# Reworked kernel tail: final RMSNorm and output stores of the four token blocks, with the last expert's sum split between TensorE and VectorE

A Trainium2 kernel in raw Bass, reviewed for correctness before it was run.

## The reference

~~~python
import jax, jax.numpy as jnp
from jax import lax
import numpy as np
D_MODEL = 2048
BATCH = 1
SEQ = 512
DEPTH = 1
GLA_HEADS = 4
GLA_KEY_WIDTH = D_MODEL // 2
GLA_VAL_WIDTH = D_MODEL
GLA_DK = GLA_KEY_WIDTH // GLA_HEADS
GLA_DV = GLA_VAL_WIDTH // GLA_HEADS
GLA_GATE_RANK = 16
GLA_GATE_NORMALIZER = 16.0
GLA_CHUNK = 64
CONV_CHANNELS = D_MODEL
CONV_KERNEL = 31
PEER_HEADS = 8
PEER_N_KEYS = 128
PEER_N_EXPERTS = PEER_N_KEYS * PEER_N_KEYS
PEER_DKEY = 256
PEER_HALF = PEER_DKEY // 2
PEER_TOPK = 16
PEER_TOKEN_BLOCK = 128
EPS = 1e-6
IN_SIZES = (GLA_KEY_WIDTH, GLA_KEY_WIDTH, GLA_VAL_WIDTH, GLA_VAL_WIDTH,
            GLA_GATE_RANK, GLA_GATE_RANK, 2 * CONV_CHANNELS, D_MODEL, D_MODEL)
IN_WIDTH = 2 * GLA_KEY_WIDTH + 2 * GLA_VAL_WIDTH + 2 * GLA_GATE_RANK + 2 * CONV_CHANNELS + 2 * D_MODEL
kernel_name = "hybrid_gla_conformer_peer_encoder"
def _rmsnorm(x, g):
    xf = x.astype(jnp.float32)
    y = xf * lax.rsqrt(jnp.mean(xf * xf, axis=-1, keepdims=True) + EPS)
    return (y * g.astype(jnp.float32)).astype(x.dtype)
def _layernorm(x, g, b):
    xf = x.astype(jnp.float32)
    mu = jnp.mean(xf, axis=-1, keepdims=True)
    xc = xf - mu
    y = xc * lax.rsqrt(jnp.mean(xc * xc, axis=-1, keepdims=True) + EPS)
    return (y * g.astype(jnp.float32) + b.astype(jnp.float32)).astype(x.dtype)
def _to_heads(t, n_heads):
    B, S, W = t.shape
    return t.reshape(B, S, n_heads, W // n_heads).transpose(0, 2, 1, 3)
def _gla_scan(q, k, v, log_a, strict):
    B, H, S, dk = q.shape
    dv = v.shape[-1]
    nc = S // GLA_CHUNK
    def chunks(t):
        return jnp.moveaxis(t.reshape(B, H, nc, GLA_CHUNK, t.shape[-1]), 2, 0)
    mask = jnp.tril(jnp.ones((GLA_CHUNK, GLA_CHUNK), bool), -1 if strict else 0)[:, :, None]
    def step(state, inp):
        qc, kc, vc, gc = inp
        b = jnp.cumsum(gc.astype(jnp.float32), axis=2)
        inter = jnp.einsum('bhid,bhde->bhie', qc * jnp.exp(b), state)
        diff = b[:, :, :, None, :] - b[:, :, None, :, :]
        decay = jnp.where(mask, jnp.exp(jnp.where(mask, diff, 0.0)), 0.0)
        scores = jnp.einsum('bhid,bhjd,bhijd->bhij', qc, kc, decay)
        intra = jnp.einsum('bhij,bhje->bhie', scores, vc)
        b_last = b[:, :, -1:, :]
        new_state = (jnp.exp(b_last[:, :, 0, :])[..., None] * state
                     + jnp.einsum('bhjd,bhje->bhde', kc * jnp.exp(b_last - b), vc))
        return new_state, inter + intra
    state0 = jnp.zeros((B, H, dk, dv), jnp.float32)
    _, o = lax.scan(step, state0, (chunks(q), chunks(k), chunks(v), chunks(log_a)))
    return jnp.moveaxis(o, 0, 2).reshape(B, H, S, dv)
def _peer(h, w_q, keys, u_tab, v_tab):
    T, D = h.shape
    def block(hb):
        tb = hb.shape[0]
        q = (hb @ w_q).reshape(tb, PEER_HEADS, 2, PEER_HALF)
        s = jnp.einsum('thcd,hcnd->thcn', q, keys).astype(jnp.float32)
        s_top, i_top = lax.top_k(s, PEER_TOPK)
        cand_s = s_top[:, :, 0, :, None] + s_top[:, :, 1, None, :]
        cand_i = i_top[:, :, 0, :, None] * PEER_N_KEYS + i_top[:, :, 1, None, :]
        cand_s = cand_s.reshape(tb, PEER_HEADS, PEER_TOPK * PEER_TOPK)
        cand_i = cand_i.reshape(tb, PEER_HEADS, PEER_TOPK * PEER_TOPK)
        best_s, best_pos = lax.top_k(cand_s, PEER_TOPK)
        idx = jnp.take_along_axis(cand_i, best_pos, axis=-1)
        gate = jax.nn.softmax(best_s, axis=-1)
        u = jnp.take(u_tab, idx, axis=0)
        act = jax.nn.gelu(jnp.einsum('thkd,td->thk', u, hb).astype(jnp.float32), approximate=False)
        w = (gate * act).astype(hb.dtype)
        return jnp.einsum('thk,thkd->td', w, jnp.take(v_tab, idx, axis=0))
    out = lax.map(block, h.reshape(T // PEER_TOKEN_BLOCK, PEER_TOKEN_BLOCK, D))
    return out.reshape(T, D)
def setup_inputs(seed: int = 0) -> dict:
    key = jax.random.key(seed)
    ks = jax.random.split(key, 24)
    L, D = DEPTH, D_MODEL
    def nrm(k, shape, scale):
        return jax.random.normal(k, shape, jnp.float32) * scale
    return {
        "x": nrm(ks[0], (BATCH, SEQ, D), 1.0),
        "norm1_g": 1.0 + nrm(ks[1], (L, D), 0.02),
        "w_in": nrm(ks[2], (L, D, IN_WIDTH), D ** -0.5),
        "gla_gk_fwd_w": nrm(ks[3], (L, GLA_GATE_RANK, GLA_KEY_WIDTH), GLA_GATE_RANK ** -0.5),
        "gla_gk_fwd_b": nrm(ks[4], (L, GLA_KEY_WIDTH), 0.1),
        "gla_gk_bwd_w": nrm(ks[5], (L, GLA_GATE_RANK, GLA_KEY_WIDTH), GLA_GATE_RANK ** -0.5),
        "gla_gk_bwd_b": nrm(ks[6], (L, GLA_KEY_WIDTH), 0.1),
        "gla_onorm_g": 1.0 + nrm(ks[7], (L, GLA_HEADS, GLA_DV), 0.02),
        "gla_w_o": nrm(ks[8], (L, GLA_VAL_WIDTH, D), GLA_VAL_WIDTH ** -0.5),
        "conv_w": nrm(ks[9], (L, CONV_KERNEL, CONV_CHANNELS), CONV_KERNEL ** -0.5),
        "conv_b": nrm(ks[10], (L, CONV_CHANNELS), 0.01),
        "conv_ln_g": 1.0 + nrm(ks[11], (L, CONV_CHANNELS), 0.02),
        "conv_ln_b": nrm(ks[12], (L, CONV_CHANNELS), 0.01),
        "conv_w_pw2": nrm(ks[13], (L, CONV_CHANNELS, D), CONV_CHANNELS ** -0.5),
        "w_out": nrm(ks[14], (L, D, D), D ** -0.5),
        "norm2_g": 1.0 + nrm(ks[15], (L, D), 0.02),
        "peer_w_q": nrm(ks[16], (L, D, PEER_HEADS * PEER_DKEY), D ** -0.5),
        "peer_keys": nrm(ks[17], (L, PEER_HEADS, 2, PEER_N_KEYS, PEER_HALF), PEER_HALF ** -0.5),
        "peer_u": nrm(ks[18], (L, PEER_N_EXPERTS, D), D ** -0.5),
        "peer_v": nrm(ks[19], (L, PEER_N_EXPERTS, D), PEER_HEADS ** -0.5),
        "final_norm_g": 1.0 + nrm(ks[20], (D,), 0.02),
    }
def reference(x, norm1_g, w_in, gla_gk_fwd_w, gla_gk_fwd_b, gla_gk_bwd_w, gla_gk_bwd_b,
              gla_onorm_g, gla_w_o, conv_w, conv_b, conv_ln_g, conv_ln_b, conv_w_pw2, w_out,
              norm2_g, peer_w_q, peer_keys, peer_u, peer_v, final_norm_g):
    B, S, D = x.shape
    offsets = np.cumsum(IN_SIZES)[:-1].tolist()
    for l in range(DEPTH):
        h = _rmsnorm(x, norm1_g[l])
        proj = h @ w_in[l]
        q, k, v, og, gkf, gkb, glu, ga, gb = jnp.split(proj, offsets, axis=-1)
        qh = _to_heads(q, GLA_HEADS) * (GLA_DK ** -0.5)
        kh = _to_heads(k, GLA_HEADS)
        vh = _to_heads(v, GLA_HEADS)
        log_af = jax.nn.log_sigmoid((gkf @ gla_gk_fwd_w[l] + gla_gk_fwd_b[l]).astype(jnp.float32)) / GLA_GATE_NORMALIZER
        log_ab = jax.nn.log_sigmoid((gkb @ gla_gk_bwd_w[l] + gla_gk_bwd_b[l]).astype(jnp.float32)) / GLA_GATE_NORMALIZER
        o_f = _gla_scan(qh, kh, vh, _to_heads(log_af, GLA_HEADS), False)
        flip = lambda t: jnp.flip(t, axis=2)
        o_b = flip(_gla_scan(flip(qh), flip(kh), flip(vh), flip(_to_heads(log_ab, GLA_HEADS)), True))
        o = (o_f + o_b).transpose(0, 2, 1, 3)
        o = _rmsnorm(o, gla_onorm_g[l])
        o = (o * jax.nn.silu(og.reshape(B, S, GLA_HEADS, GLA_DV))).reshape(B, S, GLA_VAL_WIDTH).astype(x.dtype)
        y_a = o @ gla_w_o[l]
        a_in, a_gate = jnp.split(glu, 2, axis=-1)
        u = a_in * jax.nn.sigmoid(a_gate)
        u = lax.conv_general_dilated(u, conv_w[l][:, None, :], window_strides=(1,),
                                     padding=[(CONV_KERNEL // 2, CONV_KERNEL // 2)],
                                     dimension_numbers=('NWC', 'WIO', 'NWC'),
                                     feature_group_count=CONV_CHANNELS) + conv_b[l]
        u = jax.nn.silu(_layernorm(u, conv_ln_g[l], conv_ln_b[l]))
        y_b = u @ conv_w_pw2[l]
        merged = jax.nn.sigmoid(ga) * y_a + jax.nn.sigmoid(gb) * y_b
        x = x + merged @ w_out[l]
        h2 = _rmsnorm(x, norm2_g[l]).reshape(B * S, D)
        x = x + _peer(h2, peer_w_q[l], peer_keys[l], peer_u[l], peer_v[l]).reshape(B, S, D)
    return _rmsnorm(x, final_norm_g)
_drawn_inputs = setup_inputs
def setup_inputs(seed=0):
    import zlib
    import numpy as np
    out = dict(_drawn_inputs(seed))
    spreads = {}
    factors = {'gla_gk_fwd_b': 3.084,
     'gla_gk_bwd_b': 3.06,
     'gla_onorm_g': 46.358,
     'conv_b': 4.042,
     'conv_ln_g': 40.974,
     'conv_ln_b': 80.518,
     'final_norm_g': 23.715,
     'norm2_g': 15.858}
    for name, (base, spread) in spreads.items():
        noise = np.random.default_rng([zlib.crc32(name.encode()), seed]).standard_normal(out[name].shape)
        drawn = base * np.exp(spread * noise) if base else spread * noise
        out[name] = __import__('jax').numpy.asarray(drawn.astype(out[name].dtype))
    for name, factor in factors.items():
        out[name] = (out[name] * factor).astype(out[name].dtype)
    return out
~~~

## The kernel before

This version passed the check below.

Parts that the change does not touch are left out, as marked.

~~~python
import concourse.bass as bass
from concourse import mybir
from contextlib import ExitStack
import numpy as np
P = 128
F32 = mybir.dt.float32
U32 = mybir.dt.uint32
I32 = mybir.dt.int32
ALU = mybir.AluOpType
ACT = mybir.ActivationFunctionType
AX = mybir.AxisListType
D = 2048
T = 512
KT = D // P
NB = T // P
HEADS = 4
DK = 256
DV = 512
MT = DK // P
RANK = 16
TAPS = 31
PAD = TAPS // 2
EPS = 1e-6
PH = 8
NK = 128
TOP = 16
REF = P // 2
CLAMP = 16.0 * 80.0
LOW = -3.0e38
WQ, WK, WOG, WGLU, WGATE, WGA, WGB = 0, 8, 16, 32, 48, 64, 80
OV, OOG, OGK = 2048, 4096, 6144
R_N1, R_CB, R_LG, R_LB, R_CW = 0, 1, 2, 3, 4
R_GK = R_CW + TAPS
R_N2 = R_GK + 1
ROWS = R_N2 + 1
# ... lines 36 to 38 left out
GL = P + PAD
KEEP = P - PAD
TN = T1 - PAD
TILE = 2048
RING = 4
QUART = KT // 4
HEAD_TILES = 8
# ... lines 46 to 63 left out
UNITS = NB * PH
SIDE = 3 * PH
STEPS = 2 * PH * TOP
SLOTS = 4
TURN_AT = (4, 14, 25, 36, 46, 55, 64, 73, 81)
OG_AT = (4, 7)
IT_AT = (2, 5)
X1_AT = 80
GB_AT = 79
XC_AT, SQUARE_AT = 84, 85
RSTD_AT, ROOT_AT, RECIP_AT = 89, 89, 90
SCALE1_AT, SILU1_AT = 91, 91
PW_AT = 95
# ... lines 77 to 80 left out
FIND_AT = 5
EARLY = {0: 3, 1: 4, 2: 5, 3: 6}
BEHIND_HEAD = {1: 2, 2: 4, 3: 5}
# ... lines 84 to 88 left out
SUMS_FROM = P + 106
COPY_AT = 11
CLOSE_AT, LAST_CLOSE_AT = 0, 1
PARTS_AT = (1, 2, 4, 5, 7, 8, 9, 10)
EXP_AT = 11
GATE_OUT_AT = 12
SCORES_AT = 13
SUMS_AT, ROOTS_AT, SCALE_AT = 9, 12, 14
QUERY_FROM, QUERY_STEP = 4, 4
# ... lines 98 to 117 left out
def hybrid_block(nc, x, x_t, col_rows, w_in, w_v, w_ga, w_gb, w_gk, gk_f_w, gk_b_w, onorm_g, w_o, w_oq, w_pw2, w_pwq, w_out, norm2_g, w_q,
# ... lines 119 to 122 left out
    with ctx:
        def sb(name, shape, dt=F32):
            return ctx.enter_context(nc.sbuf_tensor(name, shape, dt))
        def sem(name):
            return ctx.enter_context(nc.semaphore(name))
# ... lines 128 to 139 left out
        YB = KT * T
        YB = KT * T
        RU, MG = YB, YB + 2 * SLOTS * D
        SG = MG + 4096
# ... lines 144 to 250 left out
        REST = PH - 1
# ... lines 252 to 264 left out
                      onehot=cv[:, 0:REST, 2 * P:4 * P].rearrange("p h (a b) -> p h a b", b=TOP))
        work_1, end = topk_work(SG, 1, cand=view(arena_c, SG + 600, TOP * TOP),
                                cand2=view(arena_c, SG + 856, TOP * TOP),
                                onehot=view(arena_c, SG + 856, 1, TOP, TOP))
        assert end <= SG + 600
        work_2, end = topk_work(SG, NB2, cand=view(arena_c, MG + 512, TOP * TOP),
                                cand2=view(arena_c, MG + 768, TOP * TOP),
                                onehot=view(arena_c, MG + 1024, NB2, TOP, TOP))
        assert end <= SG + 1200
        diag1 = cols[:].rearrange("p k r -> p (k r)")[:, 0:SLOTS * P].rearrange("p (s f) -> p s f", f=P)
        HAD = 16 * STEPS // SLOTS
        def slot_of(n):
            return uv_row[n % SLOTS]
        def landed(n):
            return uv_ready[n % SLOTS], 16 * (n // SLOTS + 1)
        idx_cur2 = view(arena_c, SG + 1760, 2, TOP).bitcast(U32)
        diag = view(arena_h, 2 * D, SLOTS, P)
        act_u2 = view(arena_h, 2 * D + 512, 2, TOP)
        act_g2 = view(arena_h, 2 * D + 544, 2, TOP)
        act_w2 = view(arena_h, 2 * D + 576, 2, TOP)
        gbc_f = view(arena_h, 3 * D, D)
        sq_f = view(arena_c, MG + 2048, KT, P)
        y_last = view(arena_h, 0, D)
        ps = [ctx.enter_context(nc.psum_tensor(f"bank{n}", [P, 512], F32)) for n in range(8)]
        const_step = sem("const_step")
        consts = sem("consts")
        x_in = [sem(f"x_in{b}") for b in range(NB)]
        cols_in = sem("cols_in")
        small_in = sem("small_in")
        gkw_in = sem("gkw_in")
        gbc_in = sem("gbc_in")
        wgk_in = sem("wgk_in")
        wgk_gain = sem("wgk_gain")
        w_in_slot = [sem(f"w_slot{s}") for s in range(RING)]
        w_used = sem("w_used")
        dve_chain = sem("dve_chain")
        sp_passed = sem("sp_passed")
        pool_passed = sem("pool_passed")
        dve_passed = sem("dve_passed")
        n1_sq = sem("n1_sq")
        n1_sum = sem("n1_sum")
        n1_mm = sem("n1_mm")
        n1_ms = sem("n1_ms")
        n1_root = sem("n1_root")
        n1_done = sem("n1_done")
# ... lines 310 to 365 left out
        sm_exp = sem("sm_exp")
        s_free = sem("s_free")
        idx_ready = sem("idx_ready")
        dotted = sem("dotted")
        row_used = sem("row_used")
        act_done = sem("act_done")
        w_ready = sem("w_ready")
        diag1_ready = sem("diag1_ready")
        mix1_free = sem("mix1_free")
        idx2_ready = sem("idx2_ready")
        uv_ready = [sem(f"uv_ready{s}") for s in range(SLOTS)]
        dotted2 = sem("dotted2")
        uv_used = sem("uv_used")
        act2_done = sem("act2_done")
        diag_ready = sem("diag_ready")
        fin_bank = sem("fin_bank")
        fin_part = sem("fin_part")
        fin_sum = sem("fin_sum")
        fin_ms = sem("fin_ms")
        fin_root = sem("fin_root")
        fin_y = sem("fin_y")
        out_done = sem("out_done")
        block = ctx.enter_context(nc.Block())
        x_d = x[0].rearrange("(b p) d -> b p d", p=P)
        out_d = out[0].rearrange("(b p) d -> b p d", p=P)
        def block_of(a, b):
            return a[:, :, bass.ds(b * P, P)]
        def by_tile(a):
            return a.rearrange("p (k j) -> p k j", j=P)
        def slot_all(n):
            return wring[:, (n % RING) * TILE:(n % RING + 1) * TILE]
        def w_tile(n):
            return view(wring, (n % RING) * TILE, KT, P)
        def w_quart(n):
            return view(wring, (n % RING) * TILE, QUART, 512)
        def reached(m, first, count):
            at = m * NB * NB + first
            return reach[:, at:at + (count - 1) * (NB + 1) + 1:NB + 1, :]
        def reach_flat(m, first, count):
            at = m * NB * NB + first
            return reach[:, at:at + count, :].rearrange("p b t -> p (b t)")
        def o_bank(c):
            return ps[(4, 5, 0, 1)[c]]
        @block.sync
        def _(sp):
            sp.dma_start(cols[:], col_rows).then_inc(cols_in, 16)
            sp.dma_start(wgk, w_gk).then_inc(wgk_in, 16)
            for c in range(4):
                sp.dma_start(hT[:, 4 * c:4 * c + 4, :], x_t[:, 4 * c:4 * c + 4, :]).then_inc(x_in[c], 16)
            def load(n, i, per, src):
                hold(sp, w_used, i * per + (n + 1), sp_passed)
                sp.dma_start(slot_all(n), src).then_inc(w_in_slot[n % RING], 16)
            def loads(n, i, per, w, at, count):
                for m in range(count):
# ... lines 420 to 445 left out
                loads(SB_OG1 + 4, j, 8, w_in, j * 2 + (WGATE + 2), 2)
                loads(SB_OG1 + 6, j, 8, w_in, j * 2 + (WGLU + 2), 2)
            with sp.Fori(0, 3) as j:
                for a in range(2):
                    loads(SB_MA1 + 4 * a, j, 12, w_in, j * 4 + (WGA + 2 * a), 2)
                    loads(SB_MA1 + 4 * a + 2, j, 12, w_o, j * 4 + 2 * a, 2)
                loads(SB_MA1 + 8, j, 12, w_in, j * 2 + (WGATE + 10), 2)
                loads(SB_MA1 + 10, j, 12, w_in, j * 2 + (WGLU + 10), 2)
            for a in range(2):
                loads(SB_MA1_LAST + 4 * a, 0, 8, w_in, WGA + 12 + 2 * a, 2)
                loads(SB_MA1_LAST + 4 * a + 2, 0, 8, w_o, 12 + 2 * a, 2)
            row_loads(SB_GB1, w_in, WGB)
            row_loads(SB_PW1, w_pw2, 0)
            row_loads(SB_OUT1, w_out, 0)
            row_loads(SB_WQ1, w_q, 0)
            pair_loads(SB_MA2, w_in, WGA, w_o, 0)
            pair_loads(SB_MB2, w_in, WGB, w_pw2, 0)
            row_loads(SB_OUT2, w_out, 0)
            row_loads(SB_WQ2, w_q, 0)
            for b in range(NB - 1):
                sp.wait_ge(fin_y, b + 1)
                sp.dma_start(by_tile(out_d[b]), block_of(x2, b)).then_inc(out_done, 16)
            for half in range(2):
                part = slice(half * (D // 2), (half + 1) * (D // 2))
                sp.wait_ge(fin_y, NB + 1 + 2 * half)
                sp.dma_start(out_d[NB - 1][:, part], y_last[:, part]).then_inc(out_done, 16)
            sp.wait_ge(out_done, 16 * (NB + 1))
        @block.gpsimd
        def _(pool):
            G = nc.gpsimd
            G.memset(ident[:], 0.0).then_inc(const_step, 1)
            pool.wait_ge(const_step, 1)
            G.affine_select(out=ident[:], in_=ident[:], compare_op=ALU.not_equal, fill=1.0, base=0,
                            pattern=[[-1, P]], channel_multiplier=1).then_inc(consts, 1)
            G.memset(ones_d, 1.0 / D).then_inc(consts, 1)
            G.memset(later, 1.0).then_inc(const_step, 1)
            pool.wait_ge(const_step, 2)
            G.affine_select(out=later, in_=later, compare_op=ALU.is_ge, fill=0.0, base=-1,
                            pattern=[[-1, P]], channel_multiplier=1).then_inc(consts, 1)
            G.memset(reset, 1.0).then_inc(const_step, 1)
            pool.wait_ge(const_step, 3)
            G.memset(reset.rearrange("p (c t) -> p c t", t=P)[:, :, 0:1], 0.0).then_inc(consts, 1)
            G.iota(iota_i, pattern=[[1, TOP]], base=0, channel_multiplier=0).then_inc(const_step, 1)
            pool.wait_ge(const_step, 4)
            G.tensor_copy(iota16[:], iota_i).then_inc(consts, 1)
            for U in range(2 * PH):
                pool.wait_ge(idx_ready, U + 1)
# ... lines 493 to 514 left out
        def _(act):
            A = nc.scalar.activation
            for c in range(4):
                act.wait_ge(x_in[c], 16)
                A(sq_x[:, 4 * c:4 * c + 2, :], hT[:, 4 * c:4 * c + 2, :], ACT.Square).then_inc(n1_sq, 1)
            act.wait_ge(n1_ms, 1)
            A(rstd_x, rstd_x, ACT.Sqrt).then_inc(n1_root, 1)
            act.dma_start(gbc_o, onorm_g.rearrange("a h e -> a (h e)").broadcast_to([P, D])).then_inc(gbc_in, 16)
            with act.Fori(0, HEADS) as h:
                act.dma_start(gkw[0:RANK, :], gk_f_w[0][:, bass.ds(h * DK, DK)]).then_inc(gkw_in, 16)
                act.dma_start(gkw[32:32 + RANK, :], gk_b_w[0][:, bass.ds(h * DK, DK)]).then_inc(gkw_in, 16)
                for n in range(4):
                    act.wait_ge(q_mm, h * 4 + (n + 1))
                    dst = qT[:, n, :] if n < 2 else kT[:, n - 2, :]
                    A(dst, ps[n][:], ACT.Copy, scale=DK ** -0.5 if n < 2 else 1.0).then_inc(q_ev, 1)
                for u in range(4):
                    fwd = u < 2
# ... lines 532 to 534 left out
                    act.wait_ge(z_exp, h * 8 + (2 * u + 1))
                    A(t_abs, t_abs, ACT.Exp, scale=-1.0).then_inc(z_exp, 1)
                    act.wait_ge(z_exp, h * 8 + (2 * u + 2))
                    A(t_abs, t_abs, ACT.Ln, bias=1.0).then_inc(z_ln, 1)
                    act.wait_ge(z_dif, h * 4 + (u + 1))
                    A(t_e, t_d, ACT.Exp, scale=1.0 / 16 if fwd else -1.0 / 16).then_inc(z_dec, 1)
                    A(dec[:, u, 0:3], dif[:, 0:3], ACT.Exp, scale=1.0 / 16).then_inc(z_dec, 1)
                    act.wait_ge(z_dec, h * 12 + (3 * u + 2))
                    A(t_d, t_d, ACT.Exp, scale=-1.0 / 16 if fwd else 1.0 / 16).then_inc(z_dec, 1)
                    act.wait_ge(z_qk, h * 4 + (u + 1))
                for b in range(NB):
                    act.wait_ge(v_mm, h * 4 + (b + 1))
                    A(v_tok[:, b, :], ps[b][:], ACT.Copy).then_inc(v_ev, 1)
                for j in range(NB):
                    act.wait_ge(sc_mm, h * 4 + (j + 1))
                    A(pair_w[:, j, :], ps[4 + j][:], ACT.Copy).then_inc(sc_ev, 1)
                def ot_out(c):
                    act.wait_ge(ot_tr, h * 4 + (c + 1))
                    A(oT[:, bass.ds(h * 4, 4), c * P:c * P + P],
                      ps[6 + c % 2][:].rearrange("p (m t) -> p m t", t=P), ACT.Copy).then_inc(ot_ev, 1)
                for c in range(NB):
                    act.wait_ge(o_mm, h * 4 + (c + 1))
                    if c:
                        act.wait_ge(o_sum, h * 4 + c)
                    A(t_abs, o_bank(c)[:], ACT.Square, accum_out=small[:, 16 + c:17 + c]).then_inc(o_sum, 1)
                    act.wait_ge(o_ms, h * 4 + (c + 1))
                    A(small[:, 24 + c:25 + c], small[:, 20 + c:21 + c], ACT.Sqrt).then_inc(o_root, 1)
                    if c:
                        ot_out(c - 1)
# ... lines 564 to 586 left out
            for g in range(4):
                act.wait_ge(ln0["xc"], g + 1)
                A(sq0[:, 4 * g:4 * g + 4, :], cv[:, 4 * g:4 * g + 4, 0:P], ACT.Square).then_inc(ln0["sq"], 1)
            group_gate0(0)
            act.wait_ge(ln0["ms"], 1)
            A(root0, rstd0, ACT.Sqrt).then_inc(ln0["root"], 1)
            def ln_out(ln, t, lo, hi):
                A(cv[:, t, lo:hi], cv[:, t, lo:hi], ACT.Silu, bias=cols[:, t, R_LB:R_LB + 1],
                  scale=cols[:, t, R_LG:R_LG + 1]).then_inc(ln["act"], 1)
            for t in range(KT):
                act.wait_ge(ln0["scaled"], t // 4 + 1)
# ... lines 598 to 600 left out
            act.wait_ge(pair["m0"]["use"], 2 + 4)
            act.dma_start(block_of(x2, 0), by_tile(x_d[0])).then_inc(x_in[0], 16)
            for n in range(4, 8):
                group_gate0(n)
            for g in range(4):
                act.wait_ge(mg0_tr, g + 1)
                A(mgT0[:, 4 * g:4 * g + 4, :], by_tile(ps[2 + g][:]), ACT.Copy).then_inc(mg0_ev, 1)
            def norm2_sum(b, sq):
                A(sq, block_of(x2, b), ACT.Square, accum_out=small[:, 32 + b:33 + b]).then_inc(n2_sum, 1)
# ... lines 610 to 682 left out
            def beside(s):
# ... lines 684 to 693 left out
                if s == X1_AT:
                    act.wait_ge(pair["ma1"]["use"], 2 + 8)
                    act.dma_start(block_of(x2, 1), by_tile(x_d[1])).then_inc(x_in[1], 16)
                if 0 <= s - GB_AT < 4:
                    mb1_gates(s - GB_AT)
                if 0 <= s - SQUARE_AT < 4:
                    for t in range(4 * (s - SQUARE_AT), 4 * (s - SQUARE_AT) + 4):
                        act.wait_ge(ln1["xc"], t // 2 + 1)
                        if t >= 2:
                            act.wait_ge(ln1["sq_used"], t - 1)
                        A(sqr1[:, t % 2, :], cv[:, t, P:T], ACT.Square).then_inc(ln1["sq"], 1)
                if 0 <= s - (SQUARE_AT + 1) < 4:
                    mb1_gates(4 + s - (SQUARE_AT + 1))
                if s == ROOT_AT:
                    act.wait_ge(ln1["ms"], 1)
                    A(rstd1, rstd1, ACT.Sqrt).then_inc(ln1["root"], 1)
                if 0 <= s - SILU1_AT < 2:
                    for t in range(8 * (s - SILU1_AT), 8 * (s - SILU1_AT) + 8):
# ... lines 712 to 736 left out
                if s == X2_AT:
                    act.wait_ge(pair["m2"]["use"], 2 + 8)
                    for b in range(2, NB):
                        act.dma_start(block_of(x2, b), by_tile(x_d[b])).then_inc(x_in[b], 16)
                if s == NORM2_AT:
                    act.wait_ge(out2["free"], 4 + 8)
# ... lines 743 to 758 left out
            for s in range(2, STEPS):
                if s >= len(EARLY):
                    expert(s // TOP, s % TOP)
                if s >= SUMS_FROM:
                    k = s % TOP
                    act.wait_ge(w_ready, s + 1)
                    act.wait_ge(row_used, s + 1)
                    A(diag1[:, s % SLOTS, :], ident[:], ACT.Copy, scale=act_w[:, k:k + 1]).then_inc(diag1_ready, 1)
                beside(s)
            def unit_on_diag(U, after):
                for k in range(TOP):
                    expert(U, k, dotted2, -STEPS)
                    act.wait_ge(w_ready, U * TOP + (k + 1))
                    act.wait_ge(uv_used, U * TOP + (k + 1 - STEPS))
                    A(diag1[:, k % SLOTS, :], ident[:], ACT.Copy, scale=act_w[:, k:k + 1]).then_inc(diag1_ready, 1)
                    after(k)
            with act.Fori(2 * PH, 3 * PH - 2) as U:
# ... lines 776 to 786 left out
            def final_sums(blocks):
                for b in blocks:
                    A(sq_f, block_of(x2, b), ACT.Square, accum_out=small[:, 48 + b:49 + b]).then_inc(fin_sum, 1)
                    act.wait_ge(fin_sum, b + 1)
            def final_roots(blocks):
                for b in blocks:
                    act.wait_ge(fin_ms, b + 1)
                    A(small[:, 56 + b:57 + b], small[:, 52 + b:53 + b], ACT.Sqrt).then_inc(fin_root, 1)
            def two_units(i, after):
                for n in range(2 * TOP):
                    m, k = n // TOP, n % TOP
                    one = slice(k, k + 1)
                    act.wait_ge(dotted2, i * 2 * TOP + (PH * TOP + n + 1))
                    A(act_g2[:, m, one], act_u2[:, m, one], ACT.Gelu).then_inc(act2_done, 1)
                    act.wait_ge(act2_done, i * 4 * TOP + (2 * n + 1))
                    A(act_w2[:, m, one], act_g2[:, m, one], ACT.Copy,
                      scale=gate_all[:, bass.ds(i * 2 + (SIDE + m), 1), k]).then_inc(act2_done, 1)
                    act.wait_ge(act2_done, i * 4 * TOP + (2 * n + 2))
                    act.wait_ge(uv_used, i * 2 * TOP + (PH * TOP + n + 1))
                    A(diag[:, n % SLOTS, :], ident[:], ACT.Copy, scale=act_w2[:, m, one]).then_inc(diag_ready, 1)
                    after(n)
            def norm_beside(blocks, passed):
                def after(n):
                    if n == SUMS_AT:
                        passed()
                        final_sums(blocks)
                    if n == ROOTS_AT:
                        final_roots(blocks)
                return after
            def gains_load():
                act.wait_ge(mix1_free, 2)
                act.dma_start(gbc_f, final_g.rearrange("(a d) -> a d", a=1).broadcast_to([P, D])).then_inc(gbc_in, 16)
            two_units(0, norm_beside([0, 1], gains_load))
            two_units(1, norm_beside([2], lambda: None))
            with act.Fori(2, PH // 2) as i:
                two_units(i, lambda n: None)
            for q in range(4):
                act.wait_ge(fin_bank, q + 1)
                A(view(arena_c, MG + 2048 + 512 * q, 512), ps[q][:], ACT.Square, accum_out=small[:, 8 + q:9 + q])\
                    .then_inc(fin_part, 1)
            final_roots([NB - 1])
        @block.vector
        def _(dve):
            V = nc.vector
            chain = Chain(dve, dve_chain)
            def mean_square(dst, src, n):
                return V.tensor_scalar(small[:, dst:dst + 1], small[:, src:src + 1], 1.0 / n, EPS, ALU.mult, ALU.add)
            def inverse(dst, src):
                return V.reciprocal(small[:, dst:dst + 1], small[:, src:src + 1])
            for p in pair.values():
                dve.sem_inc(p["use"], 2)
            dve.sem_inc(og1["used"], 4)
            for o in (out0, out1):
                dve.sem_inc(o["free"], 2)
            dve.sem_inc(out2["free"], 4)
            dve.sem_inc(row_used, SLOTS)
            dve.wait_ge(cols_in, 16)
            dve.wait_ge(wgk_in, 16)
            V.tensor_tensor(wgk, wgk, cols[:, :, R_N1:R_N1 + 1].broadcast_to([P, KT, 32 + RANK]), ALU.mult)\
                .then_inc(wgk_gain, 1)
            for c in range(4):
                mine = sq_x[:, 4 * c + 2:4 * c + 4, :]
                dve.wait_ge(x_in[c], 16)
# ... lines 850 to 853 left out
            dve.wait_ge(n1_mm, 1)
            V.tensor_scalar(rstd_x, ps[0][:], EPS, None, ALU.add).then_inc(n1_ms, 1)
            dve.wait_ge(n1_root, 1)
            chain.step(V.reciprocal(rstd_x, rstd_x))
# ... lines 858 to 1175 left out
            def beside(s):
# ... lines 1177 to 1210 left out
                if s in RES1_AT:
# ... lines 1212 to 1215 left out
                    dst = x2[:, 4 * g:4 * g + 4, P:2 * P]
                    V.tensor_tensor(dst, by_tile(ps[4 + g % 2][:]), dst, ALU.add).then_inc(out1["free"], 1)
                if s == NORM1_AT + 1:
                    norm2_mean(1)
# ... lines 1220 to 1224 left out
                if s in RES2_AT:
# ... lines 1226 to 1229 left out
                    for b in range(2):
                        dve.wait_ge(out2["mm"], 2 * g + b + 1)
                        dst = x2[:, 4 * g:4 * g + 4, (2 + b) * P:(3 + b) * P]
                        V.tensor_tensor(dst, by_tile(ps[2 * (g % 2) + b][:]), dst, ALU.add).then_inc(out2["free"], 1)
                if s == NORM2_AT + 1:
                    norm2_mean(2)
# ... lines 1236 to 1283 left out
            def close_block1():
                dve.wait_ge(uv_used, SLOTS)
                add_sums(1, 4, mix1_free)
                dve.wait_ge(mix1_free, 1)
            def close_block2():
                dve.wait_ge(uv_used, PH * TOP + SLOTS)
                for q in range(4):
                    ins = V.tensor_copy(x2[:, 4 * q:4 * q + 4, 2 * P:3 * P], by_tile(ps[4 + q][:]))
                ins.then_inc(mix1_free, 1)
                dve.wait_ge(mix1_free, 2)
            def unit(U, b, after):
                for k in range(TOP):
                    s = k % SLOTS
                    dve.wait_ge(uv_ready[s], (U - 2 * PH) * (16 * TOP // SLOTS) + (HAD + 16 * (k // SLOTS + 1)))
                    row = by_tile(uv_row[s][:, 0:D])
                    V.scalar_tensor_tensor(row, row, 1.0, block_of(h2, b), ALU.mult, ALU.mult,
                                           accum_out=act_u[:, k:k + 1]).then_inc(dotted2, 1)
                    after(k)
                    if k == COPY_AT:
                        nxt = U + 1
                        V.tensor_copy(idx_cur[:, bass.ds(nxt % 2, 1), :], idx_all[:, bass.ds(nxt, 1), :])\
                            .then_inc(idx_ready, 1)
            def parts_at(steps, find_softmax, other=None):
                find, softmax = find_softmax
                def after(k):
# ... lines 1309 to 1311 left out
                        find[steps.index(k)]()
                    if k == GATE_OUT_AT:
                        softmax()
                return after
            unit(2 * PH, 2, parts_at(PARTS_AT, topk_2(1), close_block1))
            with dve.Fori(2 * PH + 1, 3 * PH - 1) as U:
                chain.enter()
                unit(U, 2, parts_at(PARTS_AT, topk_2(U - (2 * PH - 1))))
                chain.leave()
            def hand_over(k):
                if k == COPY_AT:
                    V.tensor_copy(idx_cur2[:, 0, :], idx_all[:, SIDE, :]).then_inc(idx2_ready, 1)
            unit(SIDE - 1, 2, hand_over)
            def final_means(blocks):
                for b in blocks:
                    dve.wait_ge(fin_sum, b + 1)
                    mean_square(52 + b, 48 + b, D).then_inc(fin_ms, 1)
            def final_scale(blocks):
                for b in blocks:
                    dve.wait_ge(fin_root, b + 1)
                    chain.step(inverse(60 + b, 56 + b))
                    V.scalar_tensor_tensor(block_of(x2, b), block_of(x2, b), small[:, 60 + b:61 + b],
                                           by_tile(gbc_f), ALU.mult, ALU.mult).then_inc(fin_y, 1)
            def two_units(b, lu, after, first=False):
                for n in range(2 * TOP):
                    m, k = n // TOP, n % TOP
                    s = n % SLOTS
                    dve.wait_ge(uv_ready[s], (lu + PH) * (16 * TOP // SLOTS) + (HAD + 16 * (n // SLOTS + 1)))
                    row = by_tile(uv_row[s][:, 0:D])
                    V.scalar_tensor_tensor(row, row, 1.0, block_of(h2, b), ALU.mult, ALU.mult,
                                           accum_out=act_u2[:, m, k:k + 1]).then_inc(dotted2, 1)
                    if k == TOP // 2:
                        dve.wait_ge(uv_used, lu * TOP + (PH * TOP + m * TOP + SLOTS))
                        V.tensor_copy(idx_cur2[:, 1 - m:2 - m, :], idx_all[:, bass.ds(lu + (SIDE + m + 1), 1), :])\
                            .then_inc(idx2_ready, 1)
                    if n == LAST_CLOSE_AT and first:
                        close_block2()
                    after(n)
            def norm_beside(blocks):
                def after(n):
                    if n == SUMS_AT + 1:
                        final_means(blocks)
                    if n == SCALE_AT:
                        dve.wait_ge(gbc_in, 80)
                        final_scale(blocks)
                return after
            two_units(NB - 1, 0, norm_beside([0, 1]), True)
            two_units(NB - 1, 2, norm_beside([2]))
            with dve.Fori(2, PH // 2) as j:
                two_units(NB - 1, j * 2, lambda n: None)
            dve.wait_ge(fin_part, 4)
            chain.step(V.tensor_reduce(small[:, 51:52], small[:, 8:12], AX.X, ALU.add))
            mean_square(55, 51, D).then_inc(fin_ms, 1)
            dve.wait_ge(fin_root, NB)
            chain.step(inverse(63, 59))
            for q in range(4):
                part = slice(q * 512, (q + 1) * 512)
                V.scalar_tensor_tensor(y_last[:, part], ps[q][:], small[:, 63:64], gbc_f[:, part],
                                       ALU.mult, ALU.mult).then_inc(fin_y, 1)
        @block.tensor
        def _(pe):
            M = nc.tensor.matmul
            def transposes(banks_first, n_banks, src, done, ready):
                for g in range(n_banks):
                    ready(g)
                    for q in range(4):
                        last = nc.tensor.transpose(ps[(banks_first + g) % 8][:, q * P:q * P + P],
                                                   src(4 * g + q), ident[:])
                    last.then_inc(done, 1)
            def tile_ready(n, i=None, per=0):
                if i is None:
                    pe.wait_ge(w_in_slot[n % RING], 16 * (n // RING + 1))
                else:
                    pe.wait_ge(w_in_slot[n % RING], i * (16 // RING * per) + 16 * (n // RING + 1))
            pe.sem_inc(w_used, RING - 1)
            pe.wait_ge(consts, 2)
            def square_sums(c):
                pe.wait_ge(n1_sum, c + 1)
                for m in range(2):
                    last = M(ps[0][:], ones_d, sq_x[:, 4 * c + m, :], start=c + m == 0, stop=c == 3 and m == 1)
# ... lines 1392 to 1405 left out
            gate_ranks(3)
            def project(slot, act_in, bank, lo=0, hi=T, at=0, normed=None):
                for k in range(KT):
                    if normed:
# ... lines 1410 to 1415 left out
            def scores(h, j):
                def part(bank, lo, hi, d, moving):
                    for m in range(MT):
                        last = M(ps[bank][:, lo:hi], km[:, d, m, j * P:j * P + P], moving(m),
# ... lines 1420 to 1424 left out
                pe.wait_ge(v_ev, h * 4 + (j + 1))
                part(j, 0, P, 1, lambda m: q_back[:, m, j * P:j * P + P]).then_inc(sc_mm, 1)
            def heads_out(h, c):
                pe.wait_ge(o_norm, h * 4 + (c + 1))
# ... lines 1429 to 1434 left out
            for h in range(HEADS):
                for n in range(2 * MT):
                    tile_ready(n, h, HEAD_TILES)
                    project(n, hT, n, normed=n1_done if h + n == 0 else None).then_inc(q_mm, 1)
                    if h and n == 0:
                        heads_out(h - 1, NB - 1)
# ... lines 1441 to 1488 left out
            for n in range(8):
                if n == 4:
                    pe.wait_ge(pair["glu0"]["use"], 2 + 8)
                two_tiles(SB_OG0 + 2 * n, None, 0, hT, n, 0, P).then_inc(og0["mm"], 1)
            pe.wait_ge(og0["used"], 1)
            pe.wait_ge(ln0["added"], 1)
# ... lines 1495 to 1636 left out
            def mb1_gate(n):
                if n >= 4:
                    pe.wait_ge(pair["mb1"]["sig"], n - 3)
                two_tiles(SB_GB1 + 2 * n, None, 0, hT, 4 + n % 4, P, 2 * P).then_inc(pair["mb1"]["gate"], 1)
            pe.wait_ge(pair["ma1"]["use"], 2 + 8)
            for n in range(4):
# ... lines 1643 to 1679 left out
            for c in range(2):
                tile_ready(SB_WQ2 + c, 0, 4)
                project(SB_WQ2 + c, h2T2, c, 0, T2).then_inc(pq_mm, 1)
            pe.wait_ge(row_used, SUMS_FROM + SLOTS)
            for s in range(SUMS_FROM, STEPS):
                pe.wait_ge(diag1_ready, s - SUMS_FROM + 1)
                for q in range(4):
                    last = M(ps[4 + q][:], diag1[:, s % SLOTS, :], slot_of(s)[:, D + q * 512:D + q * 512 + 512],
                             start=s == SUMS_FROM, stop=s == STEPS - 1)
                last.then_inc(uv_used if s >= STEPS - SLOTS else row_used, 1)
                if s == QUERY2_AT:
                    head_scores(2 * PH, 0, NB2, qh2)
# ... lines 1692 to 1708 left out
            def products(i, heads):
                for m in range(2):
                    for k in range(TOP):
                        n = m * TOP + k
                        pe.wait_ge(diag1_ready, i * 2 * TOP + (STEPS - SUMS_FROM + n + 1))
                        for q in range(4):
                            last = M(ps[4 + q][:], diag1[:, k % SLOTS, :], uv_row[k % SLOTS][:, D + q * 512:D + q * 512 + 512],
                                     start=False, stop=not heads and n == 2 * TOP - 1)
                        last.then_inc(uv_used, 1)
                        if not heads:
                            continue
                        first = (k - QUERY_FROM) * QUERY_STEP
                        if 0 <= first < 2 * KT:
                            for step in range(first, first + QUERY_STEP):
                                c, kk = step // KT, step % KT
                                if kk == 0:
                                    tile_ready(SB_WQ2 + 4 + 2 * m + c, i, 4)
                                last = M(ps[c][:, 0:T2], w_tile(2 * m + c)[:, kk, :], h2T2[:, kk, :],
                                         start=kk == 0, stop=kk == KT - 1)
                                if kk == 0:
                                    last.then_inc(w_used, 1)
                                if kk == KT - 1:
                                    last.then_inc(pq_mm, 1)
                        if k == SCORES_AT - 1:
                            head_scores(i * 2 + (2 * PH + 2 + m), 0, NB2, qh2)
            pe.wait_ge(mix1_free, 1)
            residual(2, 4)
            with pe.Fori(0, (PH - 2) // 2) as i:
                products(i, True)
            products((PH - 2) // 2, False)
            def last_products(i, ends):
                for n in range(2 * TOP):
                    s, end = n % SLOTS, ends and n == 2 * TOP - 1
                    pe.wait_ge(diag_ready, i * 2 * TOP + (n + 1))
                    for q in range(4):
                        last = M(ps[q][:], diag[:, s, :], uv_row[s][:, D + q * 512:D + q * 512 + 512],
                                 start=False, stop=end)
                        if end:
                            last.then_inc(fin_bank, 1)
                    if not end:
                        last.then_inc(uv_used, 1)
            pe.wait_ge(s_ev, 2 * 3 * PH)
            residual(3, 0)
            with pe.Fori(0, (UNITS - SIDE) // 2 - 1) as i:
                last_products(i, False)
            last_products((UNITS - SIDE) // 2 - 1, True)
_INS = ["x", "x_t", "col_rows", "w_in", "w_v", "w_ga", "w_gb", "w_gk", "gla_gk_fwd_w", "gla_gk_bwd_w", "gla_onorm_g",
        "gla_w_o", "w_o_quarters", "conv_w_pw2", "w_pw2_quarters", "w_out", "norm2_g", "peer_w_q", "peer_keys", "peer_uv", "final_norm_g"]
def in_tiles(w):
    n = w.shape[1] // P
    return np.ascontiguousarray(w.reshape(KT, P, n, P).transpose(2, 1, 0, 3)).reshape(n, P, KT * P)
def in_quarters(w):
    n = w.shape[1] // 512
    return np.ascontiguousarray(w.reshape(4, QUART, P, n, 512).transpose(3, 0, 2, 1, 4)).reshape(4 * n, P, QUART * 512)
def laid_out(inputs):
    w_in = inputs["w_in"][0]
    out = dict(inputs)
    out["w_in"] = in_tiles(np.concatenate([w_in[:, :OV], w_in[:, OOG:OGK], w_in[:, OGK + 2 * RANK:]], axis=1))
# ... lines 1767 to 1785 left out
def kernel(**inputs):
# ... lines 1787 to 1793 left out
    for name in _INS:
        a = np.ascontiguousarray(inputs[name])
        arrays["in_" + name] = a
        args.append(nc.dram_tensor("in_" + name, a.shape, mb.dt.from_np(a.dtype), kind="ExternalInput").ap())
    out = nc.dram_tensor("out_0", (1, T, D), mb.dt.float32, kind="ExternalOutput").ap()
# ... lines 1799 to 1802 left out
~~~

## The change

The change shortens the end of the kernel. Blocks 0 to 2 write their normalised rows into contiguous staging buffers (`y_ready`), so that their output DMAs read long runs. For the last block, the last expert's contribution to columns 1024 to 2047 is added on VectorE straight from the expert row while TensorE finishes the other two banks. The gain multiply moves ahead of the norm statistic, and the final 1/rms scaling is shared by VectorE (first half) and ScalarE (second half), with a Sqrt issued early so that its table is already loaded.

~~~diff
--- before.py
+++ after.py
@@ -282,10 +282,12 @@
         act_u2 = view(arena_h, 2 * D + 512, 2, TOP)
         act_g2 = view(arena_h, 2 * D + 544, 2, TOP)
         act_w2 = view(arena_h, 2 * D + 576, 2, TOP)
         gbc_f = view(arena_h, 3 * D, D)
+        y_ready = [view(arena_h, D, D), view(arena_c, MG, D), view(arena_h, D, D)]
         sq_f = view(arena_c, MG + 2048, KT, P)
         y_last = view(arena_h, 0, D)
+        sum_last = view(arena_h, 2 * D + D // 2, D // 2)
         ps = [ctx.enter_context(nc.psum_tensor(f"bank{n}", [P, 512], F32)) for n in range(8)]
         const_step = sem("const_step")
         consts = sem("consts")
         x_in = [sem(f"x_in{b}") for b in range(NB)]
@@ -383,8 +385,11 @@
         fin_sum = sem("fin_sum")
         fin_ms = sem("fin_ms")
         fin_root = sem("fin_root")
         fin_y = sem("fin_y")
+        fin_y_act = sem("fin_y_act")
+        fin_last = sem("fin_last")
+        fin_gain = sem("fin_gain")
         out_done = sem("out_done")
         block = ctx.enter_context(nc.Block())
         x_d = x[0].rearrange("(b p) d -> b p d", p=P)
         out_d = out[0].rearrange("(b p) d -> b p d", p=P)
@@ -463,13 +468,15 @@
             row_loads(SB_OUT2, w_out, 0)
             row_loads(SB_WQ2, w_q, 0)
             for b in range(NB - 1):
                 sp.wait_ge(fin_y, b + 1)
-                sp.dma_start(by_tile(out_d[b]), block_of(x2, b)).then_inc(out_done, 16)
-            for half in range(2):
-                part = slice(half * (D // 2), (half + 1) * (D // 2))
-                sp.wait_ge(fin_y, NB + 1 + 2 * half)
-                sp.dma_start(out_d[NB - 1][:, part], y_last[:, part]).then_inc(out_done, 16)
+                sp.dma_start(out_d[b], y_ready[b]).then_inc(out_done, 16)
+            def last_half(half):
+                return slice(half * (D // 2), (half + 1) * (D // 2))
+            sp.wait_ge(fin_y, NB + 1)
+            sp.dma_start(out_d[NB - 1][:, last_half(0)], y_last[:, last_half(0)]).then_inc(out_done, 16)
+            sp.wait_ge(fin_y_act, 2)
+            sp.dma_start(out_d[NB - 1][:, last_half(1)], y_last[:, last_half(1)]).then_inc(out_done, 16)
             sp.wait_ge(out_done, 16 * (NB + 1))
         @block.gpsimd
         def _(pool):
             G = nc.gpsimd
@@ -819,13 +826,24 @@
             two_units(0, norm_beside([0, 1], gains_load))
             two_units(1, norm_beside([2], lambda: None))
             with act.Fori(2, PH // 2) as i:
                 two_units(i, lambda n: None)
-            for q in range(4):
+            A(small[:, 12:13], small[:, 52:53], ACT.Sqrt)
+            def part_square(q, src):
+                A(view(arena_c, MG + 2048 + 512 * q, 512), src, ACT.Square, accum_out=small[:, 8 + q:9 + q])\
+                    .then_inc(fin_part, 1)
+            for q in (2, 3):
+                act.wait_ge(fin_last, q - 1)
+                part_square(q, sum_last[:, (q - 2) * 512:(q - 1) * 512])
+            for q in range(2):
                 act.wait_ge(fin_bank, q + 1)
-                A(view(arena_c, MG + 2048 + 512 * q, 512), ps[q][:], ACT.Square, accum_out=small[:, 8 + q:9 + q])\
-                    .then_inc(fin_part, 1)
+                part_square(q, ps[q][:])
             final_roots([NB - 1])
+            act.wait_ge(fin_gain, 4)
+            act.wait_ge(fin_ms, NB + 1)
+            for q in (2, 3):
+                part = slice(q * 512, (q + 1) * 512)
+                A(y_last[:, part], y_last[:, part], ACT.Copy, scale=small[:, 63:64]).then_inc(fin_y_act, 1)
         @block.vector
         def _(dve):
             V = nc.vector
             chain = Chain(dve, dve_chain)
@@ -1329,9 +1347,11 @@
             def final_scale(blocks):
                 for b in blocks:
                     dve.wait_ge(fin_root, b + 1)
                     chain.step(inverse(60 + b, 56 + b))
-                    V.scalar_tensor_tensor(block_of(x2, b), block_of(x2, b), small[:, 60 + b:61 + b],
+                    if b == 2:
+                        dve.wait_ge(out_done, 32)
+                    V.scalar_tensor_tensor(by_tile(y_ready[b]), block_of(x2, b), small[:, 60 + b:61 + b],
                                            by_tile(gbc_f), ALU.mult, ALU.mult).then_inc(fin_y, 1)
             def two_units(b, lu, after, first=False):
                 for n in range(2 * TOP):
                     m, k = n // TOP, n % TOP
@@ -1358,17 +1378,31 @@
             two_units(NB - 1, 0, norm_beside([0, 1]), True)
             two_units(NB - 1, 2, norm_beside([2]))
             with dve.Fori(2, PH // 2) as j:
                 two_units(NB - 1, j * 2, lambda n: None)
+            dve.wait_ge(uv_used, SLOTS + 2 * PH * TOP - 1)
+            dve.wait_ge(act2_done, 2 * PH * TOP)
+            for q in (2, 3):
+                part = slice(q * 512, (q + 1) * 512)
+                V.scalar_tensor_tensor(sum_last[:, (q - 2) * 512:(q - 1) * 512], uv_row[SLOTS - 1][:, D + q * 512:D + q * 512 + 512],
+                                       act_w2[:, 1, TOP - 1:TOP], ps[q][:], ALU.mult, ALU.add).then_inc(fin_last, 1)
+            for q in (2, 3):
+                part = slice(q * 512, (q + 1) * 512)
+                dve.wait_ge(fin_last, q - 1)
+                V.tensor_tensor(y_last[:, part], sum_last[:, (q - 2) * 512:(q - 1) * 512], gbc_f[:, part], ALU.mult)\
+                    .then_inc(fin_gain, 1)
+            for q in range(2):
+                part = slice(q * 512, (q + 1) * 512)
+                dve.wait_ge(fin_bank, q + 1)
+                V.tensor_tensor(y_last[:, part], ps[q][:], gbc_f[:, part], ALU.mult).then_inc(fin_gain, 1)
             dve.wait_ge(fin_part, 4)
             chain.step(V.tensor_reduce(small[:, 51:52], small[:, 8:12], AX.X, ALU.add))
             mean_square(55, 51, D).then_inc(fin_ms, 1)
             dve.wait_ge(fin_root, NB)
-            chain.step(inverse(63, 59))
-            for q in range(4):
-                part = slice(q * 512, (q + 1) * 512)
-                V.scalar_tensor_tensor(y_last[:, part], ps[q][:], small[:, 63:64], gbc_f[:, part],
-                                       ALU.mult, ALU.mult).then_inc(fin_y, 1)
+            dve.wait_ge(fin_gain, 4)
+            inverse(63, 59).then_inc(fin_ms, 1)
+            dve.wait_ge(fin_ms, NB + 1)
+            V.tensor_scalar(y_last[:, 0:D // 2], y_last[:, 0:D // 2], small[:, 63:64], None, ALU.mult).then_inc(fin_y, 1)
         @block.tensor
         def _(pe):
             M = nc.tensor.matmul
             def transposes(banks_first, n_banks, src, done, ready):
@@ -1739,11 +1773,11 @@
             def last_products(i, ends):
                 for n in range(2 * TOP):
                     s, end = n % SLOTS, ends and n == 2 * TOP - 1
                     pe.wait_ge(diag_ready, i * 2 * TOP + (n + 1))
-                    for q in range(4):
+                    for q in range(2 if end else 4):
                         last = M(ps[q][:], diag[:, s, :], uv_row[s][:, D + q * 512:D + q * 512 + 512],
-                                 start=False, stop=end)
+                                 start=False, stop=end or (ends and n == 2 * TOP - 2 and q >= 2))
                         if end:
                             last.then_inc(fin_bank, 1)
                     if not end:
                         last.then_inc(uv_used, 1)
~~~

## The check

The check is the build for the chip, then a run in the instruction-level simulator with its race detector on. The run must end, and the outputs must be finite and agree with the reference within bounds. The ways it can end:

A. it passes
B. a data race: two accesses to the same memory (SBUF, PSUM or DRAM) that nothing orders, a PSUM bank conflict among them
C. a semaphore race: a wait that different increments can meet, or an increment or clear that is not ordered with a wait and can change what the wait sees
D. deadlock or hang: instructions wait on each other for ever, whether the build finds the cycle, the simulator stops, or the run times out
E. NaN or inf turns up in an output or on the way
F. wrong values: finite, but they differ from the reference by more than the check allows
G. a read of memory that was never written or still holds another tile's data, or an access out of bounds
H. the build refuses the kernel: no space, an operand or instruction that the hardware rules do not allow, or a check of the builder such as low-precision accumulation
I. the chip stops the program with an error

## The review, before the run

**Output semaphore `fin_y` (least trust).** `NB = T // P = 4`.
- `final_scale([0, 1])` and `final_scale([2])` give three increments. The later `two_units` calls pass `lambda n: None` and add none.
- The old tail added four more, one per `q`, for a total of 7. That matched the old waits of 5 and 7.
- The new tail has one `V.tensor_scalar(y_last[:, 0:D // 2], ...).then_inc(fin_y, 1)`, so the total is 4.
- SP still executes `sp.wait_ge(fin_y, NB + 1)`, which asks for 5.
- No initial `sem_inc` of `fin_y` appears in the DVE prologue. A hidden extra increment would have let the old waits of 1, 2 and 3 pass early.
- Nothing else can raise it. SP therefore never issues either half of the last block's store and never reaches `out_done` 80. All other engines finish their own sections of the block and SP waits for ever.

**PSUM banks 0 and 1 (second place).** After `fin_bank`, ScalarE runs `part_square(q, ps[q][:])` while VectorE runs `V.tensor_tensor(y_last[:, part], ps[q][:], ...)`. No semaphore orders the two reads; the old code had VectorE wait for `fin_part` 4 first. The Trainium skill's PSUM page says that read against read from two engines on one bank and quadrant also collides on silicon. No bytes change, so a detector that compares reads with writes stays silent. One that models bank conflicts would report this before the hang.

**PSUM banks 2 and 3.** VectorE reads them after `dve.wait_ge(uv_used, SLOTS + 2 * PH * TOP - 1)`, which is 259. PE gives 4 + 128 + 96 + 31 = 259, so step n = 30 is complete. Its `stop` is set for `q >= 2`. Step 31 writes only banks 0 and 1. Safe.

**Last expert's weight and row.** `act2_done` ends at 4 × 64 = 256, and the wait is `2 * PH * TOP` = 256. Step 31 uses slot 3, which is `uv_row[SLOTS - 1]`, and VectorE already waited for its load before the dot product. The dot overwrites only columns 0 to D. Safe.

**`sum_last`.** It spans 2D+1024 to 3D in `arena_h`, above `act_w2` (ending at 2D+608) and below `gbc_f` at 3D. `fin_last` orders both readers at 1 and 2. Safe.

**`fin_part`, `fin_bank`, `fin_gain`.** They receive 4, 2 and 4 increments, and the largest waits are 4, 2 and 4. Safe.

**`fin_ms`, `fin_root`.** `fin_ms` gets 3 from the blocks, 1 from `mean_square(55, 51, D)` and 1 from `inverse(63, 59)`. The waits for 4 and `NB + 1` = 5 are both met. `fin_root` reaches 4. Safe.

**`y_last`.** ScalarE scales columns 1024 to 2047 after `fin_gain` 4 and `fin_ms` 5. VectorE scales the disjoint first half after the same counts. `fin_y_act` reaches 2, as SP asks. Safe.

**`y_ready`.** Entries 0 and 2 share a buffer, and `dve.wait_ge(out_done, 32)` needs both earlier stores complete. The third store cannot start before `fin_y` 3, so it cannot help meet that count. Entry 1 covers MG to MG+2048, below `sq_f`. The `work_2` scratch there is finished, since the last `topk_2` runs in the block-2 units. TensorE is past its query work by `close_block2`. Left-out views of these arenas cannot be checked fully.

**Early Sqrt.** It writes `small[:, 12:13]`, outside the reduced columns 8 to 11, and reads column 52, written long before.

**Numerics and operands.** Multiplying by the gain before 1/rms changes only rounding. The squares for q = 2, 3 come from the completed sum. The `scalar_tensor_tensor` has one PSUM tensor input, and the dtypes are fp32.

Chances: A 3%, B 19%, C 1%, D 73%, E 0.5%, F 1%, G 1%, H 1%, I 0.5%.

Forecast: D.

## The result

The version failed with a data race.

~~~text
PsumBankConflict: PSUM bank conflict (core 0): Activation READ(bank0) and the earlier DVE READ(bank0) both use PSUM bank 0, partitions 0-31, and nothing orders them: the earlier instruction is DVE instruction #3086 and engine Activation is only synchronized with DVE instructions through #3083. Two engines may not access one 2048-byte PSUM bank within the same 32-partition quadrant at the same time, reads included and whether or not their bytes overlap (here partitions 0-127 on DVE and 0-127 on Activation): the bank is one single-ported RAM per partition and the hardware does not arbitrate. On trn2 the NEFF runs to completion and NRT reports TRAINIUM_NC_ERROR_TYPE_PSUM_COLLISION (NRT_EXEC_COMPLETED_WITH_ERR, code 1004), a colliding read can return corrupted data and a colliding Activation or DVE write is mostly dropped; measured for every pairing of a PE write, an Activation read or write and a DVE read or write in one block, clean across quadrants and across banks. Order the two with a semaphore wait, or put them on different banks. (neuron-cc's scheduler fences such pairs, in a pass concourse does not run; Tile serializes the accesses to each PSUM bank.)
Prior Instruction I-11838 : DVE TensorTensor wait:S[fin_bank]>=1 out=[dt.float32@arena_h_set:[[8192, 128], [1, 512]]] in=[dt.float32@bank0_set:[[512, 128], [1, 512]], dt.float32@arena_h_set+6144:[[8192, 128], [1, 512]]] op=AluOpType.mult  update:S[fin_gain]++1
Current Instruction I-6301 : ACT Activation wait:S[fin_bank]>=1 out=[dt.float32@arena_c_set+26624:[[30604, 128], [1, 512]], dt.float32@small_set+8:[[64, 128], [1, 1]]] in=[dt.float32@bank0_set:[[512, 128], [1, 512]], 0, 1, 0] func=ActivationFunctionType.Square  update:S[fin_part]++1
~~~

## The repair

A later version passed the same check. Against the failing version:

~~~diff
--- before.py
+++ after.py
@@ -466,19 +466,19 @@
             pair_loads(SB_MA2, w_in, WGA, w_o, 0)
             pair_loads(SB_MB2, w_in, WGB, w_pw2, 0)
             row_loads(SB_OUT2, w_out, 0)
             row_loads(SB_WQ2, w_q, 0)
             for b in range(NB - 1):
                 sp.wait_ge(fin_y, b + 1)
                 sp.dma_start(out_d[b], y_ready[b]).then_inc(out_done, 16)
             def last_half(half):
                 return slice(half * (D // 2), (half + 1) * (D // 2))
-            sp.wait_ge(fin_y, NB + 1)
+            sp.wait_ge(fin_y, NB)
             sp.dma_start(out_d[NB - 1][:, last_half(0)], y_last[:, last_half(0)]).then_inc(out_done, 16)
             sp.wait_ge(fin_y_act, 2)
             sp.dma_start(out_d[NB - 1][:, last_half(1)], y_last[:, last_half(1)]).then_inc(out_done, 16)
             sp.wait_ge(out_done, 16 * (NB + 1))
         @block.gpsimd
         def _(pool):
             G = nc.gpsimd
             G.memset(ident[:], 0.0).then_inc(const_step, 1)
             pool.wait_ge(const_step, 1)
@@ -1384,25 +1384,27 @@
             for q in (2, 3):
                 part = slice(q * 512, (q + 1) * 512)
                 V.scalar_tensor_tensor(sum_last[:, (q - 2) * 512:(q - 1) * 512], uv_row[SLOTS - 1][:, D + q * 512:D + q * 512 + 512],
                                        act_w2[:, 1, TOP - 1:TOP], ps[q][:], ALU.mult, ALU.add).then_inc(fin_last, 1)
             for q in (2, 3):
                 part = slice(q * 512, (q + 1) * 512)
                 dve.wait_ge(fin_last, q - 1)
                 V.tensor_tensor(y_last[:, part], sum_last[:, (q - 2) * 512:(q - 1) * 512], gbc_f[:, part], ALU.mult)\
                     .then_inc(fin_gain, 1)
-            for q in range(2):
+            def gain_of(q):
                 part = slice(q * 512, (q + 1) * 512)
-                dve.wait_ge(fin_bank, q + 1)
+                dve.wait_ge(fin_part, q + 3)
                 V.tensor_tensor(y_last[:, part], ps[q][:], gbc_f[:, part], ALU.mult).then_inc(fin_gain, 1)
+            gain_of(0)
             dve.wait_ge(fin_part, 4)
             chain.step(V.tensor_reduce(small[:, 51:52], small[:, 8:12], AX.X, ALU.add))
             mean_square(55, 51, D).then_inc(fin_ms, 1)
+            gain_of(1)
             dve.wait_ge(fin_root, NB)
             dve.wait_ge(fin_gain, 4)
             inverse(63, 59).then_inc(fin_ms, 1)
             dve.wait_ge(fin_ms, NB + 1)
             V.tensor_scalar(y_last[:, 0:D // 2], y_last[:, 0:D // 2], small[:, 63:64], None, ALU.mult).then_inc(fin_y, 1)
         @block.tensor
         def _(pe):
             M = nc.tensor.matmul
             def transposes(banks_first, n_banks, src, done, ready):
~~~

## Which parts matter

Each of these was run through the same check:

- only the part of the repair at lines 475 to 475 (from `sp.wait_ge(fin_y, NB + 1)`) of the failing version: failed with a data race, as before
- only the part of the repair at lines 1393 to 1397 (from `for q in range(2):`) of the failing version: deadlocked ("DeadlockException: Deadlock detected! / simulate(): machine quiescent with 7 timeline(s) still parked — deadlock: /   core 0 I-11845: parked on SemWait { wait: SyncWait { sync_type: semaphore, id: 247, ant_name: Some("fin_gain"), wait_mode: sem_ge_imm, wait_value: Some(4), wait_reg: None }, receive_overhead_ns: 7 }")
- the repair without its part at lines 475 to 475 (from `sp.wait_ge(fin_y, NB + 1)`) of the failing version: deadlocked ("DeadlockException: Deadlock detected! / simulate(): machine quiescent with 5 timeline(s) still parked — deadlock: /   core 0 I-1212: parked on SemWait { wait: SyncWait { sync_type: semaphore, id: 244, ant_name: Some("fin_y"), wait_mode: sem_ge_imm, wait_value: Some(5), wait_reg: None }, receive_overhead_ns: 0 }")
- the repair without its part at lines 1400 to 1400 (from `dve.wait_ge(fin_root, NB)`) of the failing version: deadlocked ("DeadlockException: Deadlock detected! / simulate(): machine quiescent with 7 timeline(s) still parked — deadlock: /   core 0 I-11845: parked on SemWait { wait: SyncWait { sync_type: semaphore, id: 247, ant_name: Some("fin_gain"), wait_mode: sem_ge_imm, wait_value: Some(4), wait_reg: None }, receive_overhead_ns: 7 }")

## Why

**The fault.** In the new tail, ScalarE and VectorE read PSUM banks 0 and 1 off the same semaphore, and neither waits for the other.

- ScalarE: `for q in range(2):`, then `act.wait_ge(fin_bank, q + 1)`, then `part_square(q, ps[q][:])`.
- VectorE: `for q in range(2):`, then `dve.wait_ge(fin_bank, q + 1)`, then `V.tensor_tensor(y_last[:, part], ps[q][:], ...)`.

TensorE's last step raises `fin_bank` to 1 when bank 0 is done. That one increment releases both readers. `fin_bank` orders each of them after TensorE, but not against each other.

**The message by count.** The last VectorE increment that ScalarE waits for before its bank-0 square is `fin_last` at 2, raised by the second `scalar_tensor_tensor` into `sum_last`. After that VectorE issues the gain multiply for q = 2, the one for q = 3, and then the one on bank 0. If waits are folded into instructions, as the printed `wait:S[fin_bank]>=1` suggests, #3083 is that second `scalar_tensor_tensor`. The gains are then #3084, #3085 and #3086. This agrees with "only synchronized with DVE instructions through #3083" and with #3086 as the bank-0 TensorTensor. ScalarE's wait on `fin_gain` and VectorE's wait on `fin_part` 4 both come after the reads, so they are too late.

In the old tail VectorE read these banks only after `dve.wait_ge(fin_part, 4)` and `fin_root`. By then all of ScalarE's squares were done. Moving the gain ahead of the statistic removed that order. Bank 1 has the same pattern at q = 1; the tool stopped at bank 0.

**What removes it.** The repair replaces VectorE's wait with `dve.wait_ge(fin_part, q + 3)`. ScalarE raises `fin_part` in the order q = 2, 3, 0, 1, so 3 means the bank-0 square has completed and 4 means the bank-1 square has. The increment sits on the reading instruction itself, so this is a real order and not a silenced check. TensorE's write stays ordered before VectorE's read, through ScalarE's own `fin_bank` wait.

The lines at 1393 and 1400 belong together. The loop becomes `gain_of(0)` in one part and `gain_of(1)` in the other. Without `gain_of(1)`, the gains for q = 2, 3 and 0 bring `fin_gain` to 3. VectorE then comes to `dve.wait_ge(fin_gain, 4)` with no increment left to meet it, and ScalarE has its own wait for 4. Both runs that apply 1393 without 1400 deadlock at a wait for `fin_gain` 4. That deadlock comes from cutting the repair, not from the original code. Placing `gain_of(1)` after `mean_square` probably only overlaps work. Keeping the loop and changing only its wait to `fin_part`, together with line 475, should also do (not run).

**The second fault.** Line 475 has nothing to do with the race: alone, it leaves the data race as before. It cures another fault. `fin_y` receives three increments from `final_scale` and one from the last `tensor_scalar`, four in all, while SP waits for `NB + 1` = 5. The wait follows SP's three earlier stores in code, and VectorE's last increment comes at the end of its block, so nothing remains to raise it. The repair without line 475 deadlocks at exactly this wait. The version needed both cures; the race was reported first.

**Not settled.** Whether the bank-1 pair would be reported on its own was not run.

## On a chip

Yes, if the two reads overlap in time, which nothing in the code prevents but no run shows. The Trainium skill's PSUM page reports ScalarE-read against VectorE-read on one bank and quadrant as a measured collision: the run ends with status 1004 and colliding reads mostly return wrong data, which here would spoil the norm statistic or the output columns. Apart from this, the `fin_y` wait for 5 would by the code's own count leave SP waiting for ever.

## The review in hindsight

The review found the cause and chose another letter. It described the unordered reads of banks 0 and 1 correctly and even wrote that a detector modelling bank conflicts "would report this before the hang".

The step that went wrong is the weight put on "No bytes change, so a detector that compares reads with writes stays silent." The sentence holds for such a detector, but a forecast of D assumed that the check uses one, while outcome B in the check's own list names a PSUM bank conflict among the races. The Trainium skill's PSUM page, which the review had just cited, counts read against read as a hardware error. Together these were reason enough to treat the pair as a fault the check covers.

With both faults accepted, their order decides the forecast. The bank reads run in the middle of the tail, while the hang shows only once every engine has stopped, so the race had to come first.

The `fin_y` count, 4 increments against a wait of 5, was right: the repair without line 475 deadlocks at that wait.

## What to carry to other kernels

When a change moves a PSUM read earlier, list every engine that reads or writes the same bank and find the semaphore that orders each pair, reads against reads included. Two consumers on different engines that use one PSUM bank and quadrant, released by one producer semaphore, are ordered after the producer but not against each other; make one wait on the other's completion increment, or put them on different banks. When a tail is rewritten, recount each semaphore's increments against the final waits on other engines. If two faults are found, ask which one the run meets first: a conflict reported at an access that the stuck wait does not hold back comes before a hang that shows only when the machine is quiescent.
